# Attention phase: splitting the weight-split step into separate high and low steps, and rescheduling the last projections, weight splits and fillers among the score tiles

A Trainium2 kernel in raw Bass, reviewed for correctness before it was run.

## The reference

~~~python
import math
import jax
import jax.numpy as jnp
from jax import lax
import numpy as np
D_MODEL = 1024
BATCH = 1
SEQ = 1024
DEPTH = 1
HY_WIDTH = 768
HY_ORDER = 2
HY_SHORT_CONV = 3
HY_EMB_DIM = 33
HY_FILTER_HIDDEN = 64
HY_FAST_DECAY = 0.3
HY_SLOW_DECAY = 1.5
HY_DECAY_TARGET = 1e-2
HY_MOD_SHIFT = 0.0
HEAD_DIM = 64
HEADS_PER_GROUP = 8
DILATED_GROUPS = ((128, 1), (512, 4), (2048, 16))
N_GROUPS = 3
AT_HEADS = N_GROUPS * HEADS_PER_GROUP
AT_QKV = AT_HEADS * HEAD_DIM
AT_WIDTH = HEADS_PER_GROUP * HEAD_DIM
BAND_BLOCK = 64
NORM_EPS = 1e-6
NEG_INF = -1e30
IN_COLS = 3 * HY_WIDTH + HY_WIDTH + 3 * AT_QKV + AT_WIDTH + 2 * D_MODEL
kernel_name = 'hybrid_hyena_dilated_attn_encoder_block'
def _rmsnorm(x, g):
    xf = x.astype(jnp.float32)
    y = xf * lax.rsqrt(jnp.mean(xf * xf, axis=-1, keepdims=True) + NORM_EPS)
    return (y * g.astype(jnp.float32)).astype(x.dtype)
def _alibi_slopes(n):
    return 2.0 ** (-8.0 * jnp.arange(1, n + 1, dtype=jnp.float32) / n)
def _short_conv(z, w, b):
    L = z.shape[1]
    p = HY_SHORT_CONV // 2
    zp = jnp.pad(z, ((0, 0), (p, p), (0, 0)))
    out = b
    for j in range(HY_SHORT_CONV):
        out = out + zp[:, j:j + L] * w[j]
    return out
def _hyena_filters(L, w1, b1, w2, b2, w3, b3, w4, freq):
    f32 = jnp.float32
    t = jnp.linspace(0.0, 1.0, L, dtype=f32)[:, None]
    bands = (HY_EMB_DIM - 1) // 2
    w = 2.0 * math.pi * jnp.arange(L, dtype=f32)[:, None] / L
    f = jnp.linspace(1e-4, bands - 1, bands, dtype=f32)[None, :]
    z = jnp.concatenate([t, jnp.cos(f * w), -jnp.sin(f * w)], axis=-1)
    fr = freq.astype(f32)
    h = jnp.sin(fr * (z @ w1.astype(f32) + b1.astype(f32)))
    h = jnp.sin(fr * (h @ w2.astype(f32) + b2.astype(f32)))
    h = jnp.sin(fr * (h @ w3.astype(f32) + b3.astype(f32)))
    h = (h @ w4.astype(f32)).reshape(L, HY_ORDER, 2, HY_WIDTH)
    max_decay = math.log(HY_DECAY_TARGET) / HY_FAST_DECAY
    min_decay = math.log(HY_DECAY_TARGET) / HY_SLOW_DECAY
    deltas = jnp.linspace(min_decay, max_decay, HY_WIDTH, dtype=f32)
    decay = jnp.exp(-t * jnp.abs(deltas)[None, :])
    h = h * (decay + HY_MOD_SHIFT)[:, None, None, :]
    h_fwd, h_bwd = h[:, :, 0], h[:, :, 1]
    k_circ = jnp.concatenate([h_fwd, jnp.zeros((1, HY_ORDER, HY_WIDTH), f32), h_bwd[1:][::-1]], axis=0)
    return jnp.fft.rfft(k_circ, axis=0)
def _fft_conv(u, k_f, skip):
    L = u.shape[1]
    U = jnp.fft.rfft(u, n=2 * L, axis=1)
    y = jnp.fft.irfft(U * k_f[None], n=2 * L, axis=1)[:, :L]
    return y + u * skip.astype(jnp.float32)
def _hyena(z_in, conv_w, conv_b, w1, b1, w2, b2, w3, b3, w4, freq, skip):
    L = z_in.shape[1]
    zc = _short_conv(z_in, conv_w, conv_b).astype(jnp.float32)
    v, x1, x2 = jnp.split(zc, 3, axis=-1)
    k_f = _hyena_filters(L, w1, b1, w2, b2, w3, b3, w4, freq)
    y = x1 * _fft_conv(v, k_f[:, 0], skip[0])
    y = x2 * _fft_conv(y, k_f[:, 1], skip[1])
    return y
def _band_group(q, k, v, window, dilation, slopes):
    B, H, S, Dh = q.shape
    half = window // (2 * dilation)
    n = S // dilation
    nb = -(-n // BAND_BLOCK)
    pad = nb * BAND_BLOCK - n
    def to_blocks(t):
        t = t.reshape(B, H, n, dilation, Dh).transpose(0, 1, 3, 2, 4)
        t = jnp.pad(t, ((0, 0), (0, 0), (0, 0), (0, pad), (0, 0)))
        return t.reshape(B, H, dilation, nb, BAND_BLOCK, Dh)
    def band(t):
        tp = jnp.pad(t, ((0, 0), (0, 0), (0, 0), (1, 1), (0, 0), (0, 0)))
        return jnp.concatenate([tp[:, :, :, :-2], tp[:, :, :, 1:-1], tp[:, :, :, 2:]], axis=4)
    qb = to_blocks(q)
    kw = band(to_blocks(k))
    vw = band(to_blocks(v))
    qi = jnp.arange(nb)[:, None] * BAND_BLOCK + jnp.arange(BAND_BLOCK)[None, :]
    ki = (jnp.arange(nb)[:, None] - 1) * BAND_BLOCK + jnp.arange(3 * BAND_BLOCK)[None, :]
    rel = qi[:, :, None] - ki[:, None, :]
    valid = (jnp.abs(rel) <= half) & (ki[:, None, :] >= 0) & (ki[:, None, :] < n)
    dist = (dilation * jnp.abs(rel)).astype(jnp.float32)
    s = jnp.einsum('bhrnqd,bhrnkd->bhrnqk', qb, kw) * (HEAD_DIM ** -0.5)
    s = s - slopes[None, :, None, None, None, None] * dist[None, None, None]
    s = jnp.where(valid[None, None, None], s, NEG_INF)
    m = jnp.max(s, axis=-1)
    p = jnp.exp(s - m[..., None])
    den = jnp.sum(p, axis=-1)
    o = jnp.einsum('bhrnqk,bhrnkd->bhrnqd', p, vw) / den[..., None]
    lse = m + jnp.log(den)
    o = o.reshape(B, H, dilation, nb * BAND_BLOCK, Dh)[:, :, :, :n].transpose(0, 1, 3, 2, 4).reshape(B, H, S, Dh)
    lse = lse.reshape(B, H, dilation, nb * BAND_BLOCK)[:, :, :, :n].transpose(0, 1, 3, 2).reshape(B, H, S)
    return o, lse
def _dilated_attention(q, k, v, slopes):
    outs, lses = [], []
    for g, (window, dilation) in enumerate(DILATED_GROUPS):
        o, lse = _band_group(q[:, :, g].transpose(0, 2, 1, 3), k[:, :, g].transpose(0, 2, 1, 3),
                             v[:, :, g].transpose(0, 2, 1, 3), window, dilation, slopes)
        outs.append(o)
        lses.append(lse)
    wts = jax.nn.softmax(jnp.stack(lses, axis=0), axis=0)
    return jnp.sum(wts[..., None] * jnp.stack(outs, axis=0), axis=0)
def setup_inputs(seed: int = 0) -> dict:
    key = jax.random.key(seed)
    ks = jax.random.split(key, 20)
    f32 = jnp.float32
    def nrm(k, shape, scale):
        return jax.random.normal(k, shape, f32) * scale
    return {
        'x': nrm(ks[0], (BATCH, SEQ, D_MODEL), 1.0),
        'norm_g': 1.0 + nrm(ks[1], (DEPTH, D_MODEL), 0.05),
        'w_in': nrm(ks[2], (DEPTH, D_MODEL, IN_COLS), D_MODEL ** -0.5),
        'b_in': nrm(ks[3], (DEPTH, IN_COLS), 0.02),
        'conv_w': nrm(ks[4], (DEPTH, HY_SHORT_CONV, 3 * HY_WIDTH), HY_SHORT_CONV ** -0.5),
        'conv_b': nrm(ks[5], (DEPTH, 3 * HY_WIDTH), 0.02),
        'hf_w1': nrm(ks[6], (DEPTH, HY_EMB_DIM, HY_FILTER_HIDDEN), HY_EMB_DIM ** -0.5),
        'hf_b1': nrm(ks[7], (DEPTH, HY_FILTER_HIDDEN), 0.02),
        'hf_w2': nrm(ks[8], (DEPTH, HY_FILTER_HIDDEN, HY_FILTER_HIDDEN), HY_FILTER_HIDDEN ** -0.5),
        'hf_b2': nrm(ks[9], (DEPTH, HY_FILTER_HIDDEN), 0.02),
        'hf_w3': nrm(ks[10], (DEPTH, HY_FILTER_HIDDEN, HY_FILTER_HIDDEN), HY_FILTER_HIDDEN ** -0.5),
        'hf_b3': nrm(ks[11], (DEPTH, HY_FILTER_HIDDEN), 0.02),
        'hf_w4': nrm(ks[12], (DEPTH, HY_FILTER_HIDDEN, HY_ORDER * 2 * HY_WIDTH), 0.02),
        'hf_freq': 1.0 + nrm(ks[13], (DEPTH, HY_FILTER_HIDDEN), 0.05),
        'hy_skip': nrm(ks[14], (DEPTH, HY_ORDER, HY_WIDTH), 0.1),
        'q_norm_g': 1.0 + nrm(ks[15], (DEPTH, HEAD_DIM), 0.05),
        'k_norm_g': 1.0 + nrm(ks[16], (DEPTH, HEAD_DIM), 0.05),
        'w_hy_out': nrm(ks[17], (DEPTH, HY_WIDTH, D_MODEL), HY_WIDTH ** -0.5),
        'w_at_out': nrm(ks[18], (DEPTH, AT_WIDTH, D_MODEL), AT_WIDTH ** -0.5),
        'w_out': nrm(ks[19], (DEPTH, D_MODEL, D_MODEL), D_MODEL ** -0.5),
    }
def reference(x, norm_g, w_in, b_in, conv_w, conv_b, hf_w1, hf_b1, hf_w2, hf_b2, hf_w3, hf_b3, hf_w4,
              hf_freq, hy_skip, q_norm_g, k_norm_g, w_hy_out, w_at_out, w_out):
    B, S, _ = x.shape
    f32 = jnp.float32
    slopes = _alibi_slopes(HEADS_PER_GROUP)
    o1 = 3 * HY_WIDTH
    o2 = o1 + HY_WIDTH
    o3 = o2 + 3 * AT_QKV
    o4 = o3 + AT_WIDTH
    o5 = o4 + D_MODEL
    for i in range(DEPTH):
        xn = _rmsnorm(x, norm_g[i])
        proj = xn @ w_in[i] + b_in[i]
        hy_in, hy_gate = proj[..., :o1], proj[..., o1:o2]
        qkv, at_gate = proj[..., o2:o3], proj[..., o3:o4]
        mg_h, mg_a = proj[..., o4:o5], proj[..., o5:]
        y_h = _hyena(hy_in, conv_w[i], conv_b[i], hf_w1[i], hf_b1[i], hf_w2[i], hf_b2[i], hf_w3[i], hf_b3[i],
                     hf_w4[i], hf_freq[i], hy_skip[i])
        u_h = (y_h * jax.nn.silu(hy_gate.astype(f32))).astype(x.dtype) @ w_hy_out[i]
        q, k, v = jnp.split(qkv, 3, axis=-1)
        q = _rmsnorm(q.reshape(B, S, N_GROUPS, HEADS_PER_GROUP, HEAD_DIM), q_norm_g[i]).astype(f32)
        k = _rmsnorm(k.reshape(B, S, N_GROUPS, HEADS_PER_GROUP, HEAD_DIM), k_norm_g[i]).astype(f32)
        v = v.reshape(B, S, N_GROUPS, HEADS_PER_GROUP, HEAD_DIM).astype(f32)
        o = _dilated_attention(q, k, v, slopes).transpose(0, 2, 1, 3).reshape(B, S, AT_WIDTH)
        u_a = (o * jax.nn.silu(at_gate.astype(f32))).astype(x.dtype) @ w_at_out[i]
        merged = jax.nn.sigmoid(mg_h) * u_h + jax.nn.sigmoid(mg_a) * u_a
        x = x + merged @ w_out[i]
    return x
_drawn_inputs = setup_inputs
def setup_inputs(seed=0):
    import zlib
    import numpy as np
    out = dict(_drawn_inputs(seed))
    spreads = {}
    factors = {'hf_b1': 4.566,
     'hf_b2': 4.061,
     'hf_b3': 3.887,
     'q_norm_g': 8.0,
     'k_norm_g': 8.0,
     'hf_freq': 2.681}
    for name, (base, spread) in spreads.items():
        noise = np.random.default_rng([zlib.crc32(name.encode()), seed]).standard_normal(out[name].shape)
        drawn = base * np.exp(spread * noise) if base else spread * noise
        out[name] = jnp.asarray(drawn.astype(out[name].dtype))
    for name, factor in factors.items():
        out[name] = (out[name] * factor).astype(out[name].dtype)
    return out
~~~

## The kernel before

This version passed the check below.

Parts that the change does not touch are left out, as marked.

~~~python
from contextlib import ExitStack
import concourse.bass as bass
from concourse import mybir
F32 = mybir.dt.float32
F32R = mybir.dt.float32r
ACT = mybir.ActivationFunctionType
ALU = mybir.AluOpType
AX = mybir.AxisListType
ds = bass.ds
P = 128
D = 1024
S = 1024
KT = D // P
HALF = 512
HY = 768
HYT = HY // P
HD = 64
PAIRS = 4
GROUPS = 3
COL_GATE_HY = 3 * HY
COL_QKV = 4 * HY
COL_GATE_AT = COL_QKV + 9 * 512
COL_MIX = COL_GATE_AT + 512
NB_IN = 80
EPS = 1e-6
CH = 128
CHUNKS = HY // CH
NJ, NM = 8, 16
ROW_CONV_W, ROW_CONV_B, ROW_QG, ROW_KG, ROW_HF = 0, 54, 72, 73, 74
ROWS_B = 78
def sbuf(ctx, nc, name, shape, dt=F32):
    return ctx.enter_context(nc.sbuf_tensor(name, shape, dt))
def sems(ctx, nc, *names):
    return [ctx.enter_context(nc.semaphore(n)) for n in names]
# ... lines 35 to 45 left out
SPLIT = ((0, 0), (0, 1), (1, 0))
# ... lines 47 to 132 left out
ROUND = 12582912.0
TWO_PI = (6.28125, 0.0019350051879882812, 3.019916050e-07)
PI_BELOW = 3.1415925
# ... lines 136 to 140 left out
def hyena_in(nc, ps, keep, w_in, v_tok, x1_tok, x2_t, z_t, hf_w, dft):
# ... lines 142 to 144 left out
    with ExitStack() as ctx:
# ... lines 146 to 163 left out
        with nc.Block() as block:
# ... lines 165 to 188 left out
            def _(pe):
                def one_tile(i, last):
                    for s in range(4):
# ... lines 192 to 194 left out
                        for k in range(KT):
                            pe.wait_ge(x_low, k + 1)
                            for wp, xp in SPLIT:
                                for h in range(2):
                                    last = pe.matmul(ps[:, b + h, :], w2[:, s % 2, wp, k, :], xs[xp][:, k, h * HALF:(h + 1) * HALF],
                                                     start=(k == 0 and wp == xp), stop=(k == KT - 1 and wp == 1))
                        last.then_inc(proj_done, 1)
                        if s in (1, 2):
# ... lines 203 to 322 left out
def hyena_mix(nc, ps, keep, w_in, v_tok, x1_tok, x2_t, y_t):
    with ExitStack() as ctx:
# ... lines 325 to 344 left out
        i2 = lambda j, h: dft_sb[:, 22 + 2 * j + h, :]
        flat = lambda ap: ap.rearrange("p a c -> p (a c)") if len(ap.shape) == 3 else ap.rearrange("p a b c -> p (a b c)")
        v_in, x1_in, x2_in, y_ready, y_out = sems(ctx, nc, "v_in", "x1_in", "x2_in", "y_ready", "y_out")
        sent_f = sems(ctx, nc, *[f"sent_f{s}" for s in range(4)])
# ... lines 349 to 355 left out
        with nc.Block() as block:
# ... lines 357 to 409 left out
            def _(pe):
# ... lines 411 to 457 left out
                def data_second(c, o, following):
# ... lines 459 to 462 left out
                    for g in range(-1, 4):
                        for x in (0, 1) if g < 0 else (g + 2,) if g < 2 else ():
# ... lines 465 to 468 left out
                            last.then_inc(x_full, 1)
                        if following and g < 3:
                            filter_taps(*following, range(6 + g, 7 + g))
                        if g >= 0:
# ... lines 473 to 504 left out
            def _(act):
# ... lines 506 to 531 left out
                def data_second(c, o, following):
                    at = conv(c, o)
                    for g in range(5):
                        if g < 4 and following:
                            filter_taps(*following, [4 + g])
                        if g:
# ... lines 538 to 552 left out
            def _(dve):
# ... lines 554 to 567 left out
                def data_second(c, o, following):
# ... lines 569 to 573 left out
                    for g in range(4):
# ... lines 575 to 579 left out
                        dve.sem_inc(x_used, 1)
                        if following and g < 3:
                            filter_taps(*following, [5 + g])
                        if g >= 2:
# ... lines 584 to 612 left out
NV = 29
def score_tiles():
    tiles = []
    for t in range(8):
        k0, k1 = max(0, P * t - 64), min(S, P * t + 192)
        blocks = [(0, 64, 0), (64, 128, 1)] if t == 0 else [(0, 128, t), (128, 128 if t < 7 else 64, t + 1)]
        tiles.append(dict(g=0, q=(P * t, 1, P), k=(k0, 1, k1 - k0), w=k1 - k0, tab=64 if t == 0 else 0, blocks=blocks))
    for r in range(4):
        for t in range(2):
            blocks = [(0, 64, 9 + 3 * r), (64, 128, 10 + 3 * r)] if t == 0 else [(0, 128, 10 + 3 * r), (128, 64, 11 + 3 * r)]
            tiles.append(dict(g=1, q=(r + 512 * t, 4, P), k=(r + 256 * t, 4, 192), w=192,
                              tab=256 + (64 if t == 0 else 0), blocks=blocks))
    for r in range(8):
        tiles.append(dict(g=2, q=(r, 8, P), k=(r, 8, P), w=P, tab=512, blocks=[(0, P, 21 + r)]))
    off = 0
    for x in tiles:
# ... lines 629 to 640 left out
def attention(nc, ps, keep, w_in, alibi, att_t):
# ... lines 642 to 645 left out
    NT = len(tiles)
    blocks = [(x, b) for x in tiles for b in x["blocks"]]
    NBLK = len(blocks)
    QUADS = NBLK // 4
    v_batches = [list(range(a, min(a + 4, b))) for a0, b in ((0, 9), (9, 21), (21, 29)) for a in range(a0, b, 4)]
    NVB = len(v_batches)
    w_cols = w_view(w_in, KT)
    with ExitStack() as ctx:
        w, w_ready = keep["w_at"], keep["w_at_ready"]
        w2 = sbuf(ctx, nc, "w_at_split", [P, 2, 2, KT, P], F32R)
        qk = sbuf(ctx, nc, "qk", [P, 6, S])
        sqr = sbuf(ctx, nc, "qk_squares", [P, 2, HALF])
        rs = sbuf(ctx, nc, "qk_root", [P, 2, HALF])
        vt = sbuf(ctx, nc, "v_t", [P, S])
        vx = sbuf(ctx, nc, "v_tok_one", [P, NV, 2, HD + 1])
        gate = sbuf(ctx, nc, "at_gate", [P, S])
        table = sbuf(ctx, nc, "alibi_pair", [P, 2, 640])
        sc = sbuf(ctx, nc, "scores", [P, 2, width])
        mx = sbuf(ctx, nc, "tile_max", [P, 2, NT])
        nmx = sbuf(ctx, nc, "minus_max", [P, NT, 2])
        pts = sbuf(ctx, nc, "probs_t", [P, 2, 4, P])
        o_s = sbuf(ctx, nc, "out_t", [P, S])
        rden = sbuf(ctx, nc, "rden", [P, KT])
        diag = sbuf(ctx, nc, "rden_diag", [P, KT, P])
        mrow = diag[0:2].rearrange("p j n -> p (j n)")
        normed = sbuf(ctx, nc, "out_normed", [P, S])
        small = sbuf(ctx, nc, "small", [P, 67])
        w_high, w_low, att_out = sems(ctx, nc, "aw_high", "aw_low", "att_out")
        consts, table_in, p_full, p_free, evac, v_read, sq_ready, n_full, n_root, n_recip, qk_ready = sems(
            ctx, nc, "consts", "at_table_in", "at_p_full", "at_p_free", "at_evac", "at_v_read", "at_sq_ready", "at_n_full", "at_n_root",
            "at_n_recip", "at_qk_ready")
        sc_full, sc_ready, row_full, row_kept, row_ready, neg_full, neg_ready, exp_done = sems(
            ctx, nc, "sc_full", "sc_ready", "row_full", "row_kept", "row_ready", "neg_full", "neg_ready", "exp_done")
        vx_full, vx_ready, pt_full, pt_ready, pv_done, o_kept, den_full, rd_ready, bc_full, o_norm, o_done = sems(
            ctx, nc, "vx_full", "vx_ready", "pt_full", "pt_ready", "pv_done", "o_kept", "den_full", "rd_ready", "bc_full", "o_norm", "o_done")
        count_from_one(nc, n_root, row_kept, vx_ready, pt_ready, o_kept, o_norm, n_full, vx_full, o_done, n_recip, att_out)
        TILES10 = [(0, 0), (1, 0), (0, 1), (1, 1), (0, 2), (1, 2), (2, 0), (2, 1), (2, 2), None]
        def first_col(n):
            return COL_GATE_AT if TILES10[n] is None else COL_QKV + TILES10[n][0] * 1536 + TILES10[n][1] * 512
        def one_pair(step):
            step("split", 0)
            step("split", 1)
            for n in range(7):
                step("project", n, 0, 0, KT)
                if n:
                    step("split", n + 1)
                if n:
                    step("norm", n - 1, 0)
                    step("norm", n - 1, 1)
                step("project", n, 1, 0, KT)
            step("project", 7, 0, 0, KT // 2)
            def fillers():
                def projection(n, first):
                    return [("project", n, u // KT, u % KT, u % KT + 2) for u in range(first, 2 * KT, 2)]
                p7, p8 = projection(7, KT // 2), projection(8, 0)
                yield from [("values", 0), p7[0], ("values", 1), p7[1], ("values", 2)] + p7[2:]
                yield from [("values", 3), p8[0], ("values", 4), p8[1], ("values", 5)] + p8[2:]
                yield from [("values", 6), ("values", 7)]
            fill = fillers()
            for e in range(2):
                for n in range(0, NT, 2):
                    step("score", e, n)
                    step("score", e, n + 1)
                    for f in fill:
                        step(*f)
                        if f[0] == "project" and f[2] == 0 and f[4] == KT:
                            step("split", f[1] + 1)
                        break
            for g in range(GROUPS):
                step("max_row", g)
                step("project", 9, 0, 2 * g, 2 * g + 2)
            step("max_cols")
            step("project", 9, 0, 6, KT)
            step("exps", 0, 0, NT)
            step("exps", 1, 0, NT // 2)
            for q in range(QUADS + 1):
                if q < QUADS:
                    step("turn", 0, q)
                if q:
                    step("weigh", 0, q - 1)
            step("keep_out", 0)
            step("exps", 1, NT // 2, NT)
            for q in range(QUADS + 1):
                if q < QUADS:
                    step("turn", 1, q)
                if q == 2:
                    step("denominator", 0)
                if q in (5, 7):
                    step("divide", 0, (q - 5) // 2)
                if q:
                    step("weigh", 1, q - 1)
            step("keep_out", 1)
            step("project", 9, 1, 0, KT // 2)
            step("denominator", 1)
            step("project", 9, 1, KT // 2, KT)
            step("divide", 1, 0)
            step("divide", 1, 1)
            step("gate")
        with nc.Block() as block:
            @block.sync
            def _(sync):
                sync.dma_start(table[:], alibi[0]).then_inc(table_in, 16)
                with sync.Fori(0, PAIRS - 1) as i:
                    for n in range(2, 12):
                        sync.wait_ge(w_low, i * 10 + n - 1)
                        col = ds(i * P + (first_col(n % 10) + (P if n >= 10 else 0)), P)
                        sync.dma_start(w[:, n % 2], w_cols[:, :, col]).then_inc(w_ready[n % 2], 16)
                    sync.wait_ge(sc_ready, i * (2 * NT) + 2 * NT)
                    sync.dma_start(table[:], alibi[ds(i + 1, 1)].rearrange("a p h n -> p (a h) n")).then_inc(table_in, 16)
                    sync.wait_ge(o_done, 1 + i * 2 + 2)
# ... lines 756 to 769 left out
            def _(pe):
                pe.wait_ge(consts, 4)
                with pe.Fori(0, PAIRS) as i:
                    def project(n, h, k0, k1):
                        if k0 == 0:
                            pe.wait_ge(w_low, i * 10 + n + 1)
                            pe.wait_ge(p_free, i * 20 + 2 * n + h + 1)
                            if n == 9 and h == 1:
                                pe.wait_ge(pt_ready, 1 + i * (2 * QUADS) + 2 * QUADS)
                        for k in range(k0, k1):
                            for wp, xp in SPLIT:
                                last = pe.matmul(ps[:, h, :], w2[:, n % 2, wp, k, :], x_parts[xp][:, k, h * HALF:(h + 1) * HALF],
                                                 start=(k == 0 and wp == xp), stop=(k == KT - 1 and wp == 1))
                        if k1 == KT:
                            last.then_inc(p_full, 1)
                    def norm(n, h):
                        m = 2 * n + h
                        pe.wait_ge(sq_ready, i * 12 + m + 1)
# ... lines 788 to 791 left out
                        pe.matmul(ps[:, 2 + h, :], pair_ones, sqr[:, m % 2, :], start=True, stop=True).then_inc(n_full, 1)
                    def score(e, n):
                        x, at = tiles[n], NT * e + n
                        rows = slice(64 * e, 64 * e + 64)
                        if at == 0:
                            pe.wait_ge(qk_ready, i * 12 + 12)
                        if at >= 2:
                            pe.wait_ge(sc_ready, i * (2 * NT) + (at - 1))
                        pe.matmul(ps[:, 4 + n % 2, 0:x["w"]], tokens(qk[rows, 2 * x["g"]], x["q"]),
                                  tokens(qk[rows, 2 * x["g"] + 1], x["k"]), start=True, stop=True).then_inc(sc_full, 1)
                    def max_row(g):
                        if g == 0:
                            pe.wait_ge(sc_ready, i * (2 * NT) + 2 * NT)
                            pe.wait_ge(o_kept, 1 + i * 2)
                        pe.wait_ge(row_kept, 1 + i * 3 + g)
# ... lines 807 to 819 left out
                        last.then_inc(row_full, 1)
                    def max_cols():
                        pe.wait_ge(row_ready, i + 1)
                        pe.wait_ge(vx_ready, 1 + i * NVB + NVB)
                        for n, x in enumerate(tiles):
                            last = pe.matmul(ps[:, 2, 2 * n:2 * n + 2], tokens(mrow, x["q"]), small[0:2, 65:67], start=True, stop=True)
                        last.then_inc(neg_full, 1)
                    def values(n):
                        batch = v_batches[n]
                        pe.wait_ge(evac, i * 20 + (12 + 2 * vts[batch[0]][0] + 2))
# ... lines 830 to 834 left out
                        last.then_inc(vx_full, 1)
                    def turn(e, qd):
                        t = QUADS * e + qd
                        wait_alone(pe, keep["passed"], exp_done, i * (2 * NT) + (NT * e + tiles.index(blocks[4 * qd + 3][0]) + 1))
                        if t == 1:
                            wait_alone(pe, keep["passed"], p_free, i * 20 + 20)
# ... lines 841 to 846 left out
                    def weigh(e, qd):
                        if qd == 0:
                            pe.wait_ge(o_kept, 1 + i * 2 + e)
                            pe.wait_ge(vx_ready, 1 + i * NVB + NVB)
                        pe.wait_ge(pt_ready, 1 + i * (2 * QUADS) + (QUADS * e + qd + 1))
                        for b in range(4):
                            x, (c, keys, tile) = blocks[4 * qd + b]
                            probs = pts[0:keys, qd % 2, b, :]
                            val = vx[0:keys, tile, e, :]
                            first, step, _ = x["q"]
                            if x["g"] < 2:
                                lo = first % HALF
                                last = pe.matmul(ps[0:HD + 1, 6 + first // HALF, lo:lo + step * (P - 1) + 1:step], val, probs,
                                                 start=(x["g"] == 0 and first % HALF == 0 and c == 0), stop=False, skip_group_check=True)
                            else:
                                for t in range(2):
                                    last = pe.matmul(tokens(ps[0:HD + 1, 6 + t, :], (first, 8, 64)), val, probs[:, 64 * t:64 * t + 64],
                                                     start=False, stop=(qd == QUADS - 1 and b == 3), skip_group_check=True)
                        last.then_inc(pv_done, 1)
                    def denominator(e):
                        pe.wait_ge(o_kept, 1 + i * 2 + (e + 1))
                        if e == 0:
                            pe.wait_ge(neg_ready, i + 1)
                        else:
                            pe.wait_ge(o_norm, 1 + i * 4 + 2)
                        for j in range(KT):
                            last = pe.matmul(ps[:, 2, j:j + 1], o_s[64:65, j * P:(j + 1) * P], small[64:65, 1:2], start=True, stop=True)
                        last.then_inc(den_full, 1)
                    def divide(e, h):
                        pe.wait_ge(rd_ready, i * 4 + (2 * e + 2))
                        pe.wait_ge(o_norm, 1 + i * 4 + (2 * e + h))
                        pe.matmul(ps[0:HD, 2, :], small[:, 1:65], diag[:, 4 * h:4 * h + 4, :].rearrange("p j n -> p (j n)"),
                                  start=True, stop=True).then_inc(bc_full, 1)
                    do = dict(project=project, norm=norm, score=score, max_row=max_row, max_cols=max_cols, values=values,
                              turn=turn, weigh=weigh, denominator=denominator, divide=divide)
                    one_pair(lambda name, *a: do[name](*a) if name in do else None)
            @block.scalar
            def _(act):
                act.sem_inc(p_free, 2)
                act.wait_ge(consts, 4)
                with act.Fori(0, PAIRS) as i:
                    def split(n):
                        act.wait_ge(w_ready[n % 2], i * 80 + 16 * (n // 2 + 1))
                        if n >= 2:
                            act.wait_ge(p_full, i * 20 + 2 * n - 2)
                        act.activation(w2[:, n % 2, 0], w[:, n % 2], ACT.Copy).then_inc(w_high, 1)
                    def project(n, h, k0, k1):
                        if k1 < KT or (n, h) == (9, 0):
                            return
                        for half in (0, 1) if n == 9 else (h,):
                            keep_half(n, half)
                    def keep_half(n, h):
                        wait_alone(act, keep["passed"], p_full, i * 20 + 2 * n + h + 1)
                        half = slice(h * HALF, (h + 1) * HALF)
                        bias = cols_in[:, ds(i + first_col(n) // P, 1)]
                        if n < 6:
                            act.activation(qk[:, n, half], ps[:, h, :], ACT.Identity, bias=bias).then_inc(evac, 1)
                            wait_alone(act, keep["passed"], n_full, 1 + i * 12 + max(0, 2 * n + h - 1))
                            act.activation(sqr[:, h, :], ps[:, h, :], ACT.Square, bias=bias).then_inc(sq_ready, 1)
                            act.wait_ge(sq_ready, i * 12 + 2 * n + h + 1)
                        elif n < 9:
                            wait_alone(act, keep["passed"], vx_full, 1 + i * NVB + (0, 3, 6)[n - 6])
                            act.activation(vt[:, half], ps[:, h, :], ACT.Identity, bias=bias).then_inc(evac, 1)
                        else:
                            wait_alone(act, keep["passed"], o_done, 1 + i * 2)
                            act.activation(gate[:, half], ps[:, h, :], ACT.Silu, bias=bias).then_inc(evac, 1)
                        act.wait_ge(evac, i * 20 + 2 * n + h + 1)
                        act.sem_inc(p_free, 1)
                    def norm(n, h):
                        act.wait_ge(n_full, 1 + i * 12 + 2 * n + h + 1)
                        act.wait_ge(n_recip, 1 + i * 24 + 2 * max(0, 2 * n + h - 1))
                        act.activation(rs[:, h, :], ps[:, 2 + h, :], ACT.Sqrt, bias=small[:, 0:1], scale=1.0 / HD).then_inc(n_root, 1)
                    def exps(e, first, until):
                        act.wait_ge(neg_ready, i + 1)
                        for n in range(first, until):
                            x = tiles[n]
                            s = sc[:, e, x["off"]:x["off"] + x["w"]]
                            act.activation(s, s, ACT.Exp, bias=nmx[:, n, e:e + 1]).then_inc(exp_done, 1)
                    def keep_out(e):
                        act.wait_ge(pv_done, i * (2 * QUADS) + QUADS * (e + 1))
                        act.wait_ge(o_norm, 1 + i * 4 + 2 * e)
                        act.activation(o_s[0:HD + 1, :], ps[0:HD + 1, 6:8, :].rearrange("p a n -> p (a n)"), ACT.Copy).then_inc(o_kept, 1)
                    do = dict(split=split, project=project, norm=norm, exps=exps, keep_out=keep_out)
                    one_pair(lambda name, *a: do[name](*a) if name in do else None)
            @block.vector
            def _(dve):
                dve.tensor_scalar(small[0:2, 65:67], ident[0:2, 0:2], -1.0, None, ALU.mult).then_inc(consts, 1)
                with dve.Fori(0, PAIRS) as i:
                    def split(n):
                        dve.wait_ge(w_high, i * 10 + n + 1)
                        dve.tensor_tensor(w2[:, n % 2, 1], w[:, n % 2], w2[:, n % 2, 0].bitcast(F32), ALU.subtract).then_inc(w_low, 1)
                    def norm(n, h):
                        gain = cols_p[:, (ROW_QG, ROW_KG)[n % 2]:(ROW_QG, ROW_KG)[n % 2] + 1]
                        m = 2 * n + h
                        dve.wait_ge(n_root, 1 + i * 12 + m + 1)
                        dve.reciprocal(rs[:, h, :], rs[:, h, :]).then_inc(n_recip, 1)
                        dve.wait_ge(n_recip, 1 + i * 24 + 2 * m + 1)
                        x = qk[:, n, h * HALF:(h + 1) * HALF]
                        dve.scalar_tensor_tensor(x, x, gain, rs[:, h, :], ALU.mult, ALU.mult).then_inc(n_recip, 1)
                        dve.wait_ge(n_recip, 1 + i * 24 + 2 * m + 2)
                        dve.sem_inc(qk_ready, 1)
                    def score(e, n):
                        x = tiles[n]
                        if e == 0 and n == 0:
                            dve.wait_ge(table_in, i * 16 + 16)
                        wait_alone(dve, keep["passed"], sc_full, i * (2 * NT) + (NT * e + n + 1))
                        dve.tensor_tensor_reduce(sc[:, e, x["off"]:x["off"] + x["w"]], ps[:, 4 + n % 2, 0:x["w"]],
                                                 table[:, e, x["tab"]:x["tab"] + x["w"]], 0.125, -3e38, ALU.add, ALU.max,
                                                 mx[:, e, n:n + 1]).then_inc(sc_ready, 1)
                    def max_row(g):
                        src = ps[0:2, 6:8, :].rearrange("p a n -> p (a n)")
                        dve.wait_ge(row_full, i * 3 + (g + 1))
                        if g == 0:
                            dve.tensor_copy(mrow, src).then_inc(row_kept, 1)
                        else:
                            dve.tensor_tensor(mrow, src, mrow, ALU.max).then_inc(row_kept, 1)
                        dve.wait_ge(row_kept, 1 + i * 3 + (g + 1))
                        if g == GROUPS - 1:
                            dve.sem_inc(row_ready, 1)
                    def max_cols():
                        dve.wait_ge(neg_full, i + 1)
                        dve.tensor_copy(nmx[:].rearrange("p n e -> p (n e)"), ps[:, 2, 0:2 * NT]).then_inc(neg_ready, 1)
                    def values(n):
                        batch = v_batches[n]
                        dve.wait_ge(vx_full, 1 + i * NVB + n + 1)
                        dve.tensor_copy(vx[:, batch[0]:batch[-1] + 1, :, 0:HD],
                                        ps[:, 2, 0:P * len(batch)].rearrange("p (b e d) -> p b e d", e=2, d=HD)).then_inc(vx_ready, 1)
                    def turn(e, qd):
                        t = QUADS * e + qd
                        dve.wait_ge(pt_full, i * (2 * QUADS) + (t + 1))
                        if t >= 2:
                            dve.wait_ge(pv_done, i * (2 * QUADS) + (t - 1))
                        dve.tensor_copy(pts[:, qd % 2].rearrange("p b n -> p (b n)"), ps[:, (3, 1)[t % 2], :]).then_inc(pt_ready, 1)
                    def denominator(e):
                        dve.wait_ge(den_full, i * 2 + (e + 1))
                        dve.reciprocal(rden[:], ps[:, 2, 0:KT]).then_inc(rd_ready, 1)
                        dve.wait_ge(rd_ready, i * 4 + (2 * e + 1))
                        dve.tensor_tensor(diag[:], ident.unsqueeze(1).to_broadcast([P, KT, P]), rden[:].unsqueeze(2).to_broadcast([P, KT, P]),
                                          ALU.mult).then_inc(rd_ready, 1)
                    def divide(e, h):
                        half = slice(h * HALF, (h + 1) * HALF)
                        dve.wait_ge(bc_full, i * 4 + (2 * e + h + 1))
                        dve.wait_ge(att_out, 1 + i * 16)
                        dve.tensor_tensor(normed[64 * e:64 * e + 64, half], o_s[0:HD, half], ps[0:HD, 2, :], ALU.mult).then_inc(o_norm, 1)
                    def gated():
                        dve.wait_ge(o_norm, 1 + i * 4 + 4)
                        dve.wait_ge(evac, i * 20 + 20)
                        for h in range(2):
                            half = slice(h * HALF, (h + 1) * HALF)
                            dve.tensor_tensor(normed[:, half], normed[:, half], gate[:, half], ALU.mult).then_inc(o_done, 1)
                        dve.wait_ge(o_done, 1 + i * 2 + 2)
                    do = dict(split=split, norm=norm, score=score, max_row=max_row, max_cols=max_cols, values=values, turn=turn,
                              denominator=denominator, divide=divide, gate=gated)
                    one_pair(lambda name, *a: do[name](*a) if name in do else None)
DT = D // P
UPT = PAIRS + HYT
def merge(nc, ps, keep, w_in, w_hy, w_at, w_out, y_t, att_t, x, out):
    with ExitStack() as ctx:
        share = {"gates": sbuf(ctx, nc, "gates", [P, 2, DT, S]), "raw": sbuf(ctx, nc, "to_split", [P, 2, S])}
        share["raw_in"] = sems(ctx, nc, "raw_in0", "raw_in1")
        share["raw_high"], share["raw_low"] = sems(ctx, nc, "raw_high", "raw_low")
        sources = [att_t[k * P:(k + 1) * P, :] for k in range(PAIRS)] + [y_t[k * P:(k + 1) * P, :] for k in range(HYT)]
        sources += [w_out[k * P:(k + 1) * P, :] for k in range(KT)]
        def load_raw(eng, chunk):
            if chunk >= 2:
                eng.wait_ge(share["raw_low"], chunk - 1)
            eng.dma_start(share["raw"][:, chunk % 2, :], sources[chunk]).then_inc(share["raw_in"][chunk % 2], 16)
        def high_of_raw(act, chunk, to):
            act.wait_ge(share["raw_in"][chunk % 2], 16 * (chunk // 2 + 1))
            act.activation(to, share["raw"][:, chunk % 2, :], ACT.Copy).then_inc(share["raw_high"], 1)
        def low_of_raw(dve, chunk, to, high):
            dve.wait_ge(share["raw_high"], chunk + 1)
            dve.tensor_tensor(to, share["raw"][:, chunk % 2, :], high.bitcast(F32), ALU.subtract).then_inc(share["raw_low"], 1)
        share["load_raw"], share["high_of_raw"], share["low_of_raw"] = load_raw, high_of_raw, low_of_raw
        with ExitStack() as up:
            share["wu"] = sbuf(up, nc, "w_up", [P, 2, UPT, P])
            share["att"] = [sbuf(up, nc, n, [P, PAIRS, S], F32R) for n in ("att_high", "att_low")]
            share["up_in"] = sems(up, nc, "up_in0", "up_in1")
            def load_up(eng, i, r):
                col = ds(i * (2 * P) + r * P, P)
                eng.dma_start(share["wu"][:, r, 0:PAIRS], w_view(w_at, PAIRS)[:, :, col]).then_inc(share["up_in"][r], 16)
                eng.dma_start(share["wu"][:, r, PAIRS:UPT], w_view(w_hy, HYT)[:, :, col]).then_inc(share["up_in"][r], 16)
            share["load_up"] = load_up
            merge_gates(nc, ps, keep, share, w_in)
            merge_branches(nc, ps, keep, share)
        merge_out(nc, ps, keep, share, x, out)
def merge_gates(nc, ps, keep, share, w_in):
    x_parts, cols_in, gates, att = (keep["xn_high"], keep["xn_low"]), keep["cols_in"], share["gates"], share["att"]
    w_cols = w_view(w_in, KT)
    with ExitStack() as ctx:
        wg = sbuf(ctx, nc, "w_gates", [P, 2, KT, P])
# ... lines 1038 to 1041 left out
        with nc.Block() as block:
# ... lines 1043 to 1071 left out
            def _(pe):
                def one_tile(i, r, last):
                    for g in range(2):
                        pe.wait_ge(w_low, i * 4 + (2 * r + g + 1))
                        pe.wait_ge(free, i * 4 + (2 * r + g + 1))
                        for k in range(KT):
                            for wp, xp in SPLIT:
                                for h in range(2):
                                    mm = pe.matmul(ps[:, 4 * r + 2 * g + h, :], wg2[:, g, wp, k, :], x_parts[xp][:, k, h * HALF:(h + 1) * HALF],
                                                   start=(k == 0 and wp == xp), stop=(k == KT - 1 and wp == 1))
                        mm.then_inc(full, 1)
                schedule(one_tile, pe)
            @block.scalar
            def _(act):
# ... lines 1086 to 1090 left out
                def one_tile(i, r, last):
                    for g in range(2):
                        if not (last and g == 1):
                            high_weights(*following(i, r, g))
                        n = 2 * r + g
# ... lines 1096 to 1100 left out
                        act.sem_inc(free, 1)
                        if isinstance(i, int) and r == 0:
                            for chunk in (2 * g, 2 * g + 1):
                                share["high_of_raw"](act, chunk, att[0][:, chunk, :])
# ... lines 1105 to 1108 left out
            def _(dve):
# ... lines 1110 to 1112 left out
                def one_tile(i, r, last):
                    for g in range(2):
                        if not (last and g == 1):
                            low_weights(*following(i, r, g))
                        if isinstance(i, int) and r == 0:
                            for chunk in (2 * g, 2 * g + 1):
                                share["low_of_raw"](dve, chunk, att[1][:, chunk, :], att[0][:, chunk, :])
                low_weights(0, 0, 0)
                schedule(one_tile, dve)
def merge_branches(nc, ps, keep, share):
    gates, wu, att, up_in = share["gates"], share["wu"], share["att"], share["up_in"]
    with ExitStack() as ctx:
# ... lines 1125 to 1130 left out
        with nc.Block() as block:
# ... lines 1132 to 1146 left out
            def _(pe):
                def one_tile(i, r, last):
                    pe.wait_ge(w_low, i * 2 + (r + 1))
                    pe.wait_ge(free, i * 2 + (r + 1))
                    for first, n_k, parts, bank, done in ((0, PAIRS, att, 4 * r + 2, att_full), (PAIRS, HYT, y, 4 * r, y_full)):
                        for k in range(n_k):
                            pe.wait_ge(share["raw_low"], first + k + 1)
                            for wp, xp in SPLIT:
                                for h in range(2):
                                    mm = pe.matmul(ps[:, bank + h, :], wu2[:, r, wp, first + k, :], parts[xp][:, k, h * HALF:(h + 1) * HALF],
                                                   start=(k == 0 and wp == xp), stop=(k == n_k - 1 and wp == 1))
                        mm.then_inc(done, 1)
                schedule(one_tile, pe)
# ... lines 1160 to 1197 left out
def merge_out(nc, ps, keep, share, x, out):
    merged, xr = share["gates"][:, 0], share["gates"][:, 1]
    with ExitStack() as ctx:
# ... lines 1201 to 1204 left out
        with nc.Block() as block:
# ... lines 1206 to 1216 left out
            def _(pe):
                for t0 in range(0, KT, 4):
                    for k in range(KT):
# ... lines 1220 to 1222 left out
                        for t in range(t0, t0 + 4):
                            if t0 and k == 0:
                                pe.wait_ge(o_ready, 2 * (t - 4) + 2)
                            for mp, wp in SPLIT:
                                for h in range(2):
                                    mm = pe.matmul(ps[:, 2 * (t - t0) + h, :], m_parts[mp][:, k, t * P:(t + 1) * P], wo[wp][:, k, h * HALF:(h + 1) * HALF],
                                                   start=(k == 0 and mp == wp), stop=(k == KT - 1 and mp == 1))
                            if k == KT - 1:
                                mm.then_inc(o_full, 1)
# ... lines 1232 to 1248 left out
def program(nc, x, norm_g, w_in, b_in, conv_w, conv_b, hf_w1, hf_b1, hf_w2, hf_b2, hf_w3, hf_b3, hf_w4, hf_freq,
            hy_skip, q_norm_g, k_norm_g, w_hy_out, w_at_out, w_out, dft, z_t, decay, alibi, squares, out):
    v_tok = nc.dram_tensor("v_tok_d", (8, P, HY), F32).ap()
    x1_tok = nc.dram_tensor("x1_tok_d", (8, P, HY), F32).ap()
    x2_t = nc.dram_tensor("x2_t_d", (HY, S), F32).ap()
    y_t = nc.dram_tensor("y_t_d", (HY, S), F32).ap()
    att_t = nc.dram_tensor("att_t_d", (PAIRS * P, S), F32).ap()
    with ExitStack() as ctx:
        ps = ctx.enter_context(nc.psum_tensor("psum", [P, 8, HALF], F32))
# ... lines 1258 to 1367 left out
_INS = ["x", "norm_g", "w_in", "b_in", "conv_w", "conv_b", "hf_w1", "hf_b1", "hf_w2", "hf_b2", "hf_w3", "hf_b3", "hf_w4",
        "hf_freq", "hy_skip", "q_norm_g", "k_norm_g", "w_hy_out", "w_at_out", "w_out"]
_TABLES = ["dft", "z_t", "decay", "alibi", "squares"]
def kernel(**inputs):
# ... lines 1372 to 1378 left out
    for name in _INS + _TABLES:
        a = _np.ascontiguousarray(inputs[name] if name in inputs else tables[name])
        arrays[f"in_{name}_dram"] = a
        args[name] = nc.dram_tensor(f"in_{name}_dram", a.shape, _mybir.dt.from_np(a.dtype), kind="ExternalInput").ap()
    args["out"] = nc.dram_tensor("out_0_dram", (1, 1024, 1024), _mybir.dt.float32, kind="ExternalOutput").ap()
# ... lines 1384 to 1387 left out
~~~

## The change

The shared schedule `one_pair` used one `split` step for both the ScalarE high part and the VectorE low part of each weight tile. The change names them `high` and `low`, so that each can be placed on its own. Projection 7's first half now runs whole before the scores, with tile 8's split right behind it. Tile 9's low part comes two filler slots after its high part, so VectorE should not have to wait for ScalarE in the middle of the scores.

~~~diff
--- before.py
+++ after.py
@@ -682,36 +682,43 @@
         TILES10 = [(0, 0), (1, 0), (0, 1), (1, 1), (0, 2), (1, 2), (2, 0), (2, 1), (2, 2), None]
         def first_col(n):
             return COL_GATE_AT if TILES10[n] is None else COL_QKV + TILES10[n][0] * 1536 + TILES10[n][1] * 512
         def one_pair(step):
-            step("split", 0)
-            step("split", 1)
+            for n in range(2):
+                step("high", n)
+                step("low", n)
             for n in range(7):
                 step("project", n, 0, 0, KT)
                 if n:
-                    step("split", n + 1)
+                    step("high", n + 1)
+                    step("low", n + 1)
                 if n:
                     step("norm", n - 1, 0)
                     step("norm", n - 1, 1)
                 step("project", n, 1, 0, KT)
-            step("project", 7, 0, 0, KT // 2)
+            step("project", 7, 0, 0, KT)
+            step("high", 8)
+            step("low", 8)
             def fillers():
                 def projection(n, first):
                     return [("project", n, u // KT, u % KT, u % KT + 2) for u in range(first, 2 * KT, 2)]
-                p7, p8 = projection(7, KT // 2), projection(8, 0)
+                p7, p8 = projection(7, KT), projection(8, 0)
                 yield from [("values", 0), p7[0], ("values", 1), p7[1], ("values", 2)] + p7[2:]
                 yield from [("values", 3), p8[0], ("values", 4), p8[1], ("values", 5)] + p8[2:]
                 yield from [("values", 6), ("values", 7)]
-            fill = fillers()
+            fill = list(fillers())
+            high_at = fill.index(("project", 8, 0, KT - 2, KT))
             for e in range(2):
                 for n in range(0, NT, 2):
                     step("score", e, n)
                     step("score", e, n + 1)
-                    for f in fill:
-                        step(*f)
-                        if f[0] == "project" and f[2] == 0 and f[4] == KT:
-                            step("split", f[1] + 1)
-                        break
+                    at = (NT * e + n) // 2
+                    if at < len(fill):
+                        step(*fill[at])
+                    if at == high_at:
+                        step("high", 9)
+                    if at == high_at + 2:
+                        step("low", 9)
             for g in range(GROUPS):
                 step("max_row", g)
                 step("project", 9, 0, 2 * g, 2 * g + 2)
             step("max_cols")
@@ -884,9 +891,9 @@
             def _(act):
                 act.sem_inc(p_free, 2)
                 act.wait_ge(consts, 4)
                 with act.Fori(0, PAIRS) as i:
-                    def split(n):
+                    def high(n):
                         act.wait_ge(w_ready[n % 2], i * 80 + 16 * (n // 2 + 1))
                         if n >= 2:
                             act.wait_ge(p_full, i * 20 + 2 * n - 2)
                         act.activation(w2[:, n % 2, 0], w[:, n % 2], ACT.Copy).then_inc(w_high, 1)
@@ -925,15 +932,15 @@
                     def keep_out(e):
                         act.wait_ge(pv_done, i * (2 * QUADS) + QUADS * (e + 1))
                         act.wait_ge(o_norm, 1 + i * 4 + 2 * e)
                         act.activation(o_s[0:HD + 1, :], ps[0:HD + 1, 6:8, :].rearrange("p a n -> p (a n)"), ACT.Copy).then_inc(o_kept, 1)
-                    do = dict(split=split, project=project, norm=norm, exps=exps, keep_out=keep_out)
+                    do = dict(high=high, project=project, norm=norm, exps=exps, keep_out=keep_out)
                     one_pair(lambda name, *a: do[name](*a) if name in do else None)
             @block.vector
             def _(dve):
                 dve.tensor_scalar(small[0:2, 65:67], ident[0:2, 0:2], -1.0, None, ALU.mult).then_inc(consts, 1)
                 with dve.Fori(0, PAIRS) as i:
-                    def split(n):
+                    def low(n):
                         dve.wait_ge(w_high, i * 10 + n + 1)
                         dve.tensor_tensor(w2[:, n % 2, 1], w[:, n % 2], w2[:, n % 2, 0].bitcast(F32), ALU.subtract).then_inc(w_low, 1)
                     def norm(n, h):
                         gain = cols_p[:, (ROW_QG, ROW_KG)[n % 2]:(ROW_QG, ROW_KG)[n % 2] + 1]
@@ -994,9 +1001,9 @@
                         for h in range(2):
                             half = slice(h * HALF, (h + 1) * HALF)
                             dve.tensor_tensor(normed[:, half], normed[:, half], gate[:, half], ALU.mult).then_inc(o_done, 1)
                         dve.wait_ge(o_done, 1 + i * 2 + 2)
-                    do = dict(split=split, norm=norm, score=score, max_row=max_row, max_cols=max_cols, values=values, turn=turn,
+                    do = dict(low=low, norm=norm, score=score, max_row=max_row, max_cols=max_cols, values=values, turn=turn,
                               denominator=denominator, divide=divide, gate=gated)
                     one_pair(lambda name, *a: do[name](*a) if name in do else None)
 DT = D // P
 UPT = PAIRS + HYT
~~~

## The check

The check is the build for the chip, then a run in the instruction-level simulator with its race detector on. The run must end, and the outputs must be finite and agree with the reference within bounds. The ways it can end:

A. it passes
B. a data race: two accesses to the same memory (SBUF, PSUM or DRAM) that nothing orders, a PSUM bank conflict among them
C. a semaphore race: a wait that different increments can meet, or an increment or clear that is not ordered with a wait and can change what the wait sees
D. deadlock or hang: instructions wait on each other for ever, whether the build finds the cycle, the simulator stops, or the run times out
E. NaN or inf turns up in an output or on the way
F. wrong values: finite, but they differ from the reference by more than the check allows
G. a read of memory that was never written or still holds another tile's data, or an access out of bounds
H. the build refuses the kernel: no space, an operand or instruction that the hardware rules do not allow, or a check of the builder such as low-precision accumulation
I. the chip stops the program with an error

## The review, before the run

**Schedule bookkeeping.** NT is 8+8+8 = 24, so the two `e` passes give 24 filler slots. `p7` now holds 4 items and `p8` holds 8. With 8 `values` steps the list has 20 entries, so every filler is issued. `("project", 8, 0, KT - 2, KT)` is index 13, so `high 9` falls in slot 13 and `low 9` in slot 15. Each engine still runs ten splits per pair, so `w_high` and `w_low` keep their `i * 10` base.

**Weight buffers.** `high(8)` overwrites `w2[:, 0]`. It waits for `p_full` at `i * 20 + 14`, so both halves of projection 6 have been read. `low(n)` waits for `w_high` at `i * 10 + n + 1`, and the weight DMA waits on `w_low`. These orders are unchanged and safe.

**PSUM.** Projections use banks 0 and 1 under `p_free`. Scores use banks 4 and 5 under `sc_ready`. Values use bank 2. No bank gets a new user. `project(7, 0)` needs `p_free` of 15, which is the initial 2 plus 13 releases through `keep_half(6, 0)`.

**`vt`, the place of least trust.** `vt` is one `[P, S]` buffer shared by projections 6, 7 and 8. `keep_half(7, 0)` may overwrite it only after group 0's value batches have been read:
`wait_alone(act, keep["passed"], vx_full, 1 + i * NVB + (0, 3, 6)[n - 6])`.
For n = 7 in pair 0 this asks for `vx_full >= 4`. The semaphore starts at one, so PE must have finished `values` 0, 1 and 2. Those sit in filler slots 0, 2 and 4.

Each engine's program order after projection 6 is now:

- ScalarE runs `keep_half(7, 0)`, because `step("project", 7, 0, 0, KT)` has `k1 == KT`. It then runs `high(8)`.
- VectorE runs `norm` 5 and then `low(8)`. `score(0, 0)`, `score(0, 1)` and its `values(0)` copy come later.
- PE runs `project(7, 0)`, `score(0, 0)`, `score(0, 1)`, `values(0)`, then `score(0, 2)`.

PE can issue scores 0 and 1 without `sc_ready`, and `values(0)` has its `evac` count of 14. `score(0, 2)` has `at = 2` and waits for `sc_ready >= 1`. Only VectorE's `score(0, 0)` makes that increment.

VectorE is in front of it at `low(8)`, waiting for `w_high >= 9`. Eight high parts have been made, and the ninth is `high(8)` on ScalarE. ScalarE is in front of that at `keep_half(7, 0)`, where `vx_full` is at most 2 and 4 is needed. The missing increments come from PE's `values(1)` and `values(2)`, which lie behind `score(0, 2)`.

The cycle is closed: PE waits for VectorE, VectorE for ScalarE, and ScalarE for PE. No other engine makes the missing increments, and each engine runs its stream in order. It happens in pair 0.

**Why the old order worked.** There projection 7's first half ended in slot 3, and `split 8` came after it. VectorE had already done scores 0 to 7 and the copies for `values` 0 and 1. PE's scores 8 and 9 needed `sc_ready` of only 7 and 8, so PE reached `values(2)` in slot 4 and released ScalarE. Moving the end of the half and `low 8` ahead of every score removes that slack.

**Later slots, had they been reached.** `keep_half(8, 0)` in slot 13 needs `values` 0 to 5, the last of which is in slot 11. That is fine, as is `low 9` two slots later.

**Numerics and build.** The arithmetic, shapes and dtypes are unchanged. The `index` lookup finds its tuple.

Chances: A 2%, B 1%, C 1%, D 94%, E 0.5%, F 0.5%, G 0.5%, H 0.5%, I 0%.

Forecast: D

## The result

The version deadlocked.

~~~text
DeadlockException: Deadlock detected!
simulate(): machine quiescent with 10 timeline(s) still parked — deadlock:
  core 0 I-4965: parked on DeviceAcquire { device: Engine { engine: PE, component: WAIT_STAGE }, role: OTHER, parts: DeviceParts { mask: 65535, mode: 0 } }
  core 0 I-4965: parked on SemWait { wait: SyncWait { sync_type: semaphore, id: 198, ant_name: Some("sc_ready"), wait_mode: sem_ge_reg, wait_value: None, wait_reg: Some("PE_tmp_4962") }, receive_overhead_ns: 29 }
  core 0 I-4967: parked on DeviceAcquire { device: Engine { engine: PE, component: WAIT_STAGE }, role: OTHER, parts: DeviceParts { mask: 65535, mode: 0 } }
  core 0 I-6090: parked on SemWait { wait: SyncWait { sync_type: semaphore, id: 205, ant_name: Some("vx_full"), wait_mode: sem_ge_reg, wait_value: None, wait_reg: Some("Activation_tmp_6087") }, receive_overhead_ns: 4 }
  core 0 I-6431: parked on SemWait { wait: SyncWait { sync_type: semaphore, id: 183, ant_name: Some("aw_high"), wait_mode: sem_ge_reg, wait_value: None, wait_reg: Some("DVE_tmp_6428") }, receive_overhead_ns: 7 }
  core 0 I-6904: parked on SemWait { wait: SyncWait { sync_type: semaphore, id: 96, ant_name: Some("barrier_Pool_Activation_PE_DVE_SP_gather"), wait_mode: sem_ge_imm, wait_value: Some(4), wait_reg: None }, receive_overhead_ns: 8 }
  core 0 I-8820: parked on SemWait { wait: SyncWait { sync_type: semaphore, id: 184, ant_name: Some("aw_low"), wait_mode: sem_ge_reg, wait_value: None, wait_reg: Some("SP_tmp_4368") }, receive_overhead_ns: 0 }
  core 0 I-8854: parked on DeviceAcquire { device: Engine { engine: DVE, component: WAIT_STAGE }, role: OTHER, parts: DeviceParts { mask: 65535, mode: 0 } }
  Core 0: DVE waits for ACT, ACT waits for PE, PE waits for DVE.
  The program has branches, so an instruction said to be still to come may never run.
  Core 0: DVE is stuck at I-6431 (TensorTensor, kernel.py:944): aw_high (Sem183) is 8 and must be >= 9. ACT I-5770 (Activation, kernel.py:899) adds 1 on each pass of its loop, and ACT is stuck in that loop at I-6090; 9 more instructions would add to it.
  Core 0: ACT is stuck at I-6090 (EventSemaphore, just before kernel.py:916): vx_full (Sem205) is 2 and must be >= 4. PE I-4959 (Matmult, kernel.py:841) adds 1 on each pass of its loop, and PE is stuck in that loop at I-4965; 7 more instructions would add to it.
  Core 0: PE is stuck at I-4965 (Matmult, kernel.py:807): sc_ready (Sem198) is 0 and must be >= 1. DVE I-8898 (ISA, kernel.py:960) would add 1, but comes 5 instructions after I-6431, where DVE is stuck; 47 more instructions would add to it.
[cut]
~~~

## The repair

A later version passed the same check. Against the failing version:

~~~diff
--- before.py
+++ after.py
@@ -690,40 +690,38 @@
                 step("project", n, 0, 0, KT)
                 if n:
                     step("high", n + 1)
                     step("low", n + 1)
                 if n:
                     step("norm", n - 1, 0)
                     step("norm", n - 1, 1)
                 step("project", n, 1, 0, KT)
             step("project", 7, 0, 0, KT)
-            step("high", 8)
-            step("low", 8)
             def fillers():
                 def projection(n, first):
                     return [("project", n, u // KT, u % KT, u % KT + 2) for u in range(first, 2 * KT, 2)]
                 p7, p8 = projection(7, KT), projection(8, 0)
                 yield from [("values", 0), p7[0], ("values", 1), p7[1], ("values", 2)] + p7[2:]
                 yield from [("values", 3), p8[0], ("values", 4), p8[1], ("values", 5)] + p8[2:]
                 yield from [("values", 6), ("values", 7)]
             fill = list(fillers())
-            high_at = fill.index(("project", 8, 0, KT - 2, KT))
+            high_at = {fill.index(("values", 2)): 8, fill.index(("project", 8, 0, KT - 2, KT)): 9}
             for e in range(2):
                 for n in range(0, NT, 2):
                     step("score", e, n)
                     step("score", e, n + 1)
                     at = (NT * e + n) // 2
                     if at < len(fill):
                         step(*fill[at])
-                    if at == high_at:
-                        step("high", 9)
-                    if at == high_at + 2:
-                        step("low", 9)
+                    if at in high_at:
+                        step("high", high_at[at])
+                    if at - 2 in high_at:
+                        step("low", high_at[at - 2])
             for g in range(GROUPS):
                 step("max_row", g)
                 step("project", 9, 0, 2 * g, 2 * g + 2)
             step("max_cols")
             step("project", 9, 0, 6, KT)
             step("exps", 0, 0, NT)
             step("exps", 1, 0, NT // 2)
             for q in range(QUADS + 1):
                 if q < QUADS:
~~~

## Which parts matter

Each of these was run through the same check:

- only the part of the repair at lines 699 to 700 (from `step("high", 8)`) of the failing version: deadlocked, as before
- the repair without its part at lines 699 to 700 (from `step("high", 8)`) of the failing version: deadlocked, as before

## Why

The fault is the place of two added steps, right after `step("project", 7, 0, 0, KT)` and before the score loop:

`step("high", 8)`
`step("low", 8)`

PE, ScalarE and VectorE walk the same `one_pair`, each issuing its own steps in that order. In pair 0, after projection 6:

- ScalarE: `keep_half(7, 0)`, then `high(8)`.
- VectorE: `low(8)`, then `score(0, 0)`; its `norm(5, …)` lies before projection 6's second half.
- PE: `project(7, 0)`, `score(0, 0)`, `score(0, 1)`, `values(0)`, `score(0, 2)`; only later `values(1)` and `values(2)`.

**Who waits for whom.**

- VectorE stands in `low(8)`, which needs `w_high` at `i * 10 + n + 1` = 9. Tiles 0 to 7 give 8. The message agrees: "aw_high (Sem183) is 8 and must be >= 9". The ninth increment is `high(8)` on ScalarE.
- ScalarE stands before it, in `keep_half(7, 0)`, at `vx_full, 1 + i * NVB + (0, 3, 6)[n - 6]` = 4. The semaphore starts at one and only `values(0)` has run: "vx_full (Sem205) is 2 and must be >= 4". This wait keeps `vt` from being overwritten before the group 0 values are read. `values(1)` and `values(2)` would raise it.
- PE stands before those, in `score(0, 2)`. With `at` = 2 it waits for `sc_ready` >= 1: "sc_ready (Sem198) is 0 and must be >= 1". VectorE's `score(0, 0)` would raise it, and that lies behind `low(8)`.

With NVB = 8 and 48 scores per pair, all three required values fit `i` = 0 only. SP parked on `aw_low` fits a weight load held up by the missing low part. The barrier wait is not in the cycle that the tool names.

**The repair.** It deletes the two steps and issues tile 8's split from the score loop. The dictionary puts `high` 8 at the slot of `("values", 2)`, slot 4, and `low` 8 two slots later, slot 6. VectorE has then done scores 0 to 13 before it waits for `high(8)`. To reach `values(2)`, PE's scores 8 and 9 need `sc_ready` of only 7 and 8. PE therefore gets there, ScalarE passes `keep_half(7, 0)` and runs `high(8)`, and `low(8)` comes before PE's first use of tile 8 in slot 8. This cures the cycle: no wait is weakened.

On ScalarE the move of `high` 8 changes nothing, since ScalarE issues nothing between `keep_half(7, 0)` and slot 4 (the projection steps there return at once). The cure therefore lies in where VectorE meets `low` 8. Keeping `high` 8 early and moving only `low` 8 should work too (not run).

**What the partial runs show.** Both halves are needed.

- Everything but the deletion still deadlocks: the early `low(8)` is still there.
- The deletion alone also deadlocks. By the code, tile 8 is then never split. PE's `project(8, 0)` in slot 8 needs `w_low` = 9, and the next increment is `low(9)` in slot 15, behind VectorE scores that PE has not issued. That run's message is not shown, so this path is read from the code.

**Not part of the fault.** The rename of `split`, the list in place of the generator, and tile 9's slots 13 and 15, which the repair keeps, play no part. Finishing projection 7's first half before the scores also stays in the passing version, so that alone is harmless.

## On a chip

Yes, the chip would hang: each engine would stand in its own stream on a semaphore that only another stuck engine can raise, whatever the timing. This rests on the code's waits and on the Trainium skill, page "Debugging Trainium Hangs", which names an unsatisfiable set of semaphore waits as a cause of a kernel-level hang. It was not run on a chip.

## The review in hindsight

The review was right, in both letter and cause. The deciding step was to write out each engine's own order after projection 6 and put numbers on the three waits: "Eight high parts have been made", "`vx_full` is at most 2 and 4 is needed", and `score(0, 2)` "waits for `sc_ready >= 1`". The tool's message gives the same three values and the same order of engines.

It also explained why the old schedule ran, by counting that scores 8 and 9 needed only 7 and 8 increments of `sc_ready`. The same count shows why the repaired schedule is free of the cycle.

One point is sharper after the runs. The review laid the loss of slack on "Moving the end of the half and `low 8` ahead of every score". The repair keeps the first of these moves and passes, so with `high 8` behind `keep_half(7, 0)`, moving `low 8` on VectorE was enough.

## What to carry to other kernels

When a shared schedule is reordered, list the new order for each engine separately. For every wait that moved, ask whether the engine that must raise it first needs something lying behind that wait. Follow the chain through buffer-release waits as well, such as the one that guards `vt`: here the cycle ran through a third engine, PE, on which neither `high` 8 nor `low` 8 runs. Moving a producer and its consumer together does not help if the consumer's engine must first serve the producer's own upstream wait, and deleting the early step without placing it again starves the later user.
